# A change to a kernel

A Trainium2 kernel in Tile. Each change is traced through the code before it is run; then its result is given, and at the end why.

## The reference

~~~python
import math
import jax, jax.numpy as jnp
from jax import lax
import numpy as np
D_MODEL = 2048
BATCH = 1
SEQ = 256
DEPTH = 2
DEC_BATCH = 8
DEC_SEQ = 8
PAST_LEN = 2048
PAGE_SIZE = 128
GLA_HEADS = 4
GLA_KEY_DIM = D_MODEL // 2
GLA_VAL_DIM = D_MODEL
GLA_HEAD_K = GLA_KEY_DIM // GLA_HEADS
GLA_HEAD_V = GLA_VAL_DIM // GLA_HEADS
GLA_GATE_RANK = 16
GLA_GATE_TAU = 16.0
GLA_CHUNK = 64
GLA_IN_WIDTH = 2 * GLA_KEY_DIM + 2 * GLA_VAL_DIM + GLA_GATE_RANK
SG_WIDTH = D_MODEL
SG_GROUPS = 8
SG_GROUP_DIM = SG_WIDTH // SG_GROUPS
SG_CHUNK = 128
D_FF = 4 * D_MODEL
N_MIXERS = 2
N_GLA = (DEPTH + 1) // 2
N_SG = DEPTH // 2
DEEPNORM_ALPHA = (2.0 * DEPTH) ** 0.25
DEEPNORM_BETA = (8.0 * DEPTH) ** -0.25
LN_EPS = 1e-5
HEAD_NORM_EPS = 1e-6
kernel_name = "gla_gmlp_hybrid_deepnorm_step"
def layer_norm(x, g, b):
    xf = x.astype(jnp.float32)
    mu = jnp.mean(xf, axis=-1, keepdims=True)
    var = jnp.mean(jnp.square(xf - mu), axis=-1, keepdims=True)
    return ((xf - mu) * lax.rsqrt(var + LN_EPS) * g + b).astype(x.dtype)
def gla_chunked(q, k, v, log_a, s0):
    bsz, t, h, _ = q.shape
    dv = v.shape[-1]
    c = min(GLA_CHUNK, t)
    n = -(-t // c)
    pad = n * c - t
    def prep(a):
        a = jnp.pad(a.astype(jnp.float32), ((0, 0), (0, pad), (0, 0), (0, 0)))
        return a.reshape(bsz, n, c, h, a.shape[-1]).transpose(1, 0, 3, 2, 4)
    qc, kc, vc, gc = prep(q), prep(k), prep(v), prep(log_a)
    causal = jnp.tril(jnp.ones((c, c), dtype=bool))
    def step(s, inp):
        qi, ki, vi, gi = inp
        b = jnp.cumsum(gi, axis=-2)
        b_last = b[..., -1:, :]
        q_dec = qi * jnp.exp(b)
        k_inv = ki * jnp.exp(-b)
        k_to_end = ki * jnp.exp(b_last - b)
        scores = jnp.where(causal, jnp.einsum('bhtk,bhsk->bhts', q_dec, k_inv), 0.0)
        o = (jnp.einsum('bhtk,bhkv->bhtv', q_dec, s)
             + jnp.einsum('bhts,bhsv->bhtv', scores, vi))
        s_new = (jnp.exp(b_last[..., 0, :])[..., None] * s
                 + jnp.einsum('bhsk,bhsv->bhkv', k_to_end, vi))
        return s_new, o
    s_fin, o = lax.scan(step, s0.astype(jnp.float32), (qc, kc, vc, gc))
    o = o.transpose(1, 0, 3, 2, 4).reshape(bsz, n * c, h, dv)[:, :t]
    return o, s_fin
def gla_mixer(x, w_in, w_gate, b_gate, norm_g, w_out, s0):
    bsz, t, _ = x.shape
    proj = x @ w_in
    q, k, v, r, g_low = jnp.split(
        proj, [GLA_KEY_DIM, 2 * GLA_KEY_DIM, 2 * GLA_KEY_DIM + GLA_VAL_DIM,
               2 * GLA_KEY_DIM + 2 * GLA_VAL_DIM], axis=-1)
    q = q.reshape(bsz, t, GLA_HEADS, GLA_HEAD_K) * (GLA_HEAD_K ** -0.5)
    k = k.reshape(bsz, t, GLA_HEADS, GLA_HEAD_K)
    v = v.reshape(bsz, t, GLA_HEADS, GLA_HEAD_V)
    gate_logit = (g_low @ w_gate + b_gate).astype(jnp.float32)
    log_a = (jax.nn.log_sigmoid(gate_logit) / GLA_GATE_TAU).reshape(bsz, t, GLA_HEADS, GLA_HEAD_K)
    o, s_fin = gla_chunked(q, k, v, log_a, s0)
    o = o * lax.rsqrt(jnp.mean(jnp.square(o), axis=-1, keepdims=True) + HEAD_NORM_EPS) * norm_g
    o = o.reshape(bsz, t, GLA_VAL_DIM).astype(x.dtype) * jax.nn.silu(r)
    return o @ w_out, s_fin.astype(s0.dtype)
def sg_mixer(x, w_in, b_in, v_norm_g, v_norm_b, w_spatial, b_spatial, w_out):
    bsz, t, _ = x.shape
    z = jax.nn.gelu(x @ w_in + b_in, approximate=False)
    u, v = jnp.split(z, 2, axis=-1)
    v = layer_norm(v, v_norm_g, v_norm_b)
    n = -(-t // SG_CHUNK)
    pad = n * SG_CHUNK - t
    vp = jnp.pad(v, ((0, 0), (0, pad), (0, 0))).reshape(bsz, n, SG_CHUNK, SG_GROUPS, SG_GROUP_DIM)
    causal = jnp.tril(jnp.ones((SG_CHUNK, SG_CHUNK), dtype=bool))
    w_causal = jnp.where(causal, w_spatial, 0.0).astype(v.dtype)
    mixed = jnp.einsum('gts,bnsgd->bntgd', w_causal, vp) + b_spatial.T[:, :, None]
    mixed = mixed.reshape(bsz, n * SG_CHUNK, SG_WIDTH)[:, :t]
    return (u * mixed) @ w_out, v
def sq_relu_mlp(x, w1, w2):
    return jnp.square(jax.nn.relu(x @ w1)) @ w2
def setup_inputs(seed: int = 0) -> dict:
    key = jax.random.key(seed)
    ks = jax.random.split(key, 24)
    nrm = lambda k, shape, s: jax.random.normal(k, shape, jnp.float32) * s
    return {
        "x_prompt": nrm(ks[0], (BATCH, SEQ, D_MODEL), 1.0),
        "x_sample": nrm(ks[1], (DEC_BATCH, DEC_SEQ, D_MODEL), 1.0),
        "state_gla": nrm(ks[2], (N_GLA, DEC_BATCH, GLA_HEADS, GLA_HEAD_K, GLA_HEAD_V), 1.0),
        "gla_w_in": nrm(ks[3], (N_GLA, D_MODEL, GLA_IN_WIDTH), D_MODEL ** -0.5),
        "gla_w_gate": nrm(ks[4], (N_GLA, GLA_GATE_RANK, GLA_KEY_DIM), GLA_GATE_RANK ** -0.5),
        "gla_b_gate": nrm(ks[5], (N_GLA, GLA_KEY_DIM), 0.1),
        "gla_norm_g": 1.0 + nrm(ks[6], (N_GLA, GLA_HEADS, GLA_HEAD_V), 0.02),
        "gla_w_out": nrm(ks[7], (N_GLA, GLA_VAL_DIM, D_MODEL), GLA_VAL_DIM ** -0.5 * DEEPNORM_BETA),
        "sg_w_in": nrm(ks[8], (N_SG, D_MODEL, 2 * SG_WIDTH), D_MODEL ** -0.5),
        "sg_b_in": nrm(ks[9], (N_SG, 2 * SG_WIDTH), 0.02),
        "sg_v_norm_g": 1.0 + nrm(ks[10], (N_SG, SG_WIDTH), 0.02),
        "sg_v_norm_b": nrm(ks[11], (N_SG, SG_WIDTH), 0.02),
        "sg_w_spatial": nrm(ks[12], (N_SG, SG_GROUPS, SG_CHUNK, SG_CHUNK), SG_CHUNK ** -0.5),
        "sg_b_spatial": 1.0 + nrm(ks[13], (N_SG, SG_GROUPS, SG_CHUNK), 0.02),
        "sg_w_out": nrm(ks[14], (N_SG, SG_WIDTH, D_MODEL), SG_WIDTH ** -0.5 * DEEPNORM_BETA),
        "mlp_w1": nrm(ks[15], (DEPTH, D_MODEL, D_FF), D_MODEL ** -0.5),
        "mlp_w2": nrm(ks[16], (DEPTH, D_FF, D_MODEL), D_FF ** -0.5 * DEEPNORM_BETA),
        "ln1_g": 1.0 + nrm(ks[17], (DEPTH, D_MODEL), 0.02),
        "ln1_b": nrm(ks[18], (DEPTH, D_MODEL), 0.02),
        "ln2_g": 1.0 + nrm(ks[19], (DEPTH, D_MODEL), 0.02),
        "ln2_b": nrm(ks[20], (DEPTH, D_MODEL), 0.02),
    }
def reference(x_prompt, x_sample, state_gla, gla_w_in, gla_w_gate, gla_b_gate, gla_norm_g,
              gla_w_out, sg_w_in, sg_b_in, sg_v_norm_g, sg_v_norm_b, sg_w_spatial,
              sg_b_spatial, sg_w_out, mlp_w1, mlp_w2, ln1_g, ln1_b, ln2_g, ln2_b):
    def run(x, gla_state0):
        new_gla, new_v = [], []
        for i in range(DEPTH):
            j = i // N_MIXERS
            if i % N_MIXERS == 0:
                h, s = gla_mixer(x, gla_w_in[j], gla_w_gate[j], gla_b_gate[j], gla_norm_g[j],
                                 gla_w_out[j], gla_state0[j])
                new_gla.append(s)
            else:
                h, v_rows = sg_mixer(x, sg_w_in[j], sg_b_in[j], sg_v_norm_g[j], sg_v_norm_b[j],
                                     sg_w_spatial[j], sg_b_spatial[j], sg_w_out[j])
                new_v.append(v_rows)
            x = layer_norm(DEEPNORM_ALPHA * x + h, ln1_g[i], ln1_b[i])
            x = layer_norm(DEEPNORM_ALPHA * x + sq_relu_mlp(x, mlp_w1[i], mlp_w2[i]), ln2_g[i], ln2_b[i])
        return x, jnp.stack(new_gla), jnp.stack(new_v)
    zero_state = jnp.zeros((N_GLA, x_prompt.shape[0], GLA_HEADS, GLA_HEAD_K, GLA_HEAD_V), state_gla.dtype)
    y_prompt, new_state_gla_prompt, _ = run(x_prompt, zero_state)
    y_sample, new_state_gla_sample, new_sg_v_sample = run(x_sample, state_gla)
    return (y_prompt, y_sample, new_state_gla_prompt, new_state_gla_sample, new_sg_v_sample)
_drawn_inputs = setup_inputs
def setup_inputs(seed=0):
    import zlib
    import numpy as np
    out = dict(_drawn_inputs(seed))
    spreads = {}
    factors = {'gla_norm_g': 22.099, 'sg_v_norm_g': 8.079, 'sg_v_norm_b': 8.262, 'sg_b_spatial': 26.13}
    for name, (base, spread) in spreads.items():
        noise = np.random.default_rng([zlib.crc32(name.encode()), seed]).standard_normal(out[name].shape)
        drawn = base * np.exp(spread * noise) if base else spread * noise
        out[name] = __import__('jax').numpy.asarray(drawn.astype(out[name].dtype))
    for name, factor in factors.items():
        out[name] = (out[name] * factor).astype(out[name].dtype)
    return out
~~~

## The kernel

This version passes the check below. Parts that the changes do not touch are left out, as marked.

~~~python
from contextlib import ExitStack
import concourse.bass as bass
import concourse.tile as tile
from concourse import mybir
from concourse._compat import with_exitstack
from concourse.masks import make_identity
F32 = mybir.dt.float32
F32R = mybir.dt.float32r
I32 = mybir.dt.int32
BF16 = mybir.dt.bfloat16
AF = mybir.ActivationFunctionType
ALU = mybir.AluOpType
AX = mybir.AxisListType
P = 128
D = 2048
KT = D // P
TP = 256
DB, DS = 8, 8
T = TP + DB * DS
TW = T + 2
H = 4
DK, DV = 256, 512
CH = 64
# ... lines 24 to 28 left out
UK = 4
UN = 256
NU = KT // UK
# ... lines 32 to 36 left out
V_SB, V_SG, V_SBB = 152, 184, 200
V_N = 216
class Ring:
    def __init__(self, pool, tag):
        self.pool, self.tag, self.gap = pool, tag, False
    def part(self, p, name):
# ... lines 43 to 47 left out
class Side:
    def __init__(self, steps, units):
        self.steps, self.units = list(steps), units
# ... lines 51 to 58 left out
class Spread:
    def __init__(self, steps, units):
        self.steps, self.units, self.done, self.called = list(steps), units, 0, 0
# ... lines 62 to 71 left out
def step_kernel(ctx: ExitStack, tc: tile.TileContext, A):
    nc = tc.nc
    uid = [0]
    def nm(s):
        uid[0] += 1
        return f"{s}_{uid[0]}"
    cp = ctx.enter_context(tc.tile_pool(name="cp", bufs=1))
    big = ctx.enter_context(tc.tile_pool(name="big", bufs=1))
    wraw = ctx.enter_context(tc.tile_pool(name="wraw", bufs=3))
    wa = ctx.enter_context(tc.tile_pool(name="wa", bufs=4))
    mm = ctx.enter_context(tc.tile_pool(name="mm", bufs=4, space=bass.MemoryType.PSUM))
    gls = ExitStack()
    gl = gls.enter_context(tc.tile_pool(name="gl", bufs=4, space=bass.MemoryType.PSUM))
    mx = None
    rings = [Ring(wa, "a")]
    turn = [0]
# ... lines 88 to 93 stand in the diff
        return (mx if banks[0] > 3 else mm).tile([P, n], F32, tag="mm", name=nm("mm"), padded_shape=[P, 512])
    def gltile(n=512):
        return gl.tile([P, n], F32, tag="gl", name=nm("gl"), padded_shape=[P, 512])
    vec = cp.tile([P, V_N], F32, tag="vec", name="vec")
    nc.gpsimd.dma_start(vec[:], A["vec"])
    ident = cp.tile([P, P], F32, tag="ident", name="ident")
    make_identity(nc, ident[:])
    ones = cp.tile([P, P], F32, tag="ones", name="ones")
    nc.vector.memset(ones[:], 1.0)
    ones_r = cp.tile([P, P], F32R, tag="ones_r", name="ones_r")
    nc.vector.memset(ones_r[:].bitcast(F32), 1.0)
    eps_l = cp.tile([P, 1], F32, tag="epsl", name="eps_l")
    nc.vector.memset(eps_l[:], LN_EPS)
    eps_h = cp.tile([P, 1], F32, tag="epsh", name="eps_h")
    nc.vector.memset(eps_h[:], HEAD_EPS)
    ks_all = cp.tile([P, H, 2, DB * DS], F32, tag="ks", name="ks_all")
# ... lines 110 to 115 stand in the diff
    def unit(w, row0, q, col0, ring):
        raw = wraw.tile([P, UK, UN], F32, tag="raw", name=nm("raw"))
        src = w[row0 // (UK * P) + q, col0 // UN]
        hi = ring.part("h", nm("wh"))
        lo = ring.part("l", nm("wl"))
        units[0] += 1
        step = 2 if units[0] <= 2 else UK
        for k in range(0, UK, step):
            nc.sync.dma_start(raw[:, k : k + step, :], src[:, k : k + step, :])
        step = 1 if units[0] == 1 else step
        for k in range(0, UK, step):
            ks = slice(k, k + step)
            if units[0] == 1:
                before_unit(k)
            nc.scalar.copy(hi[:, ks, :], raw[:, ks, :])
            nc.vector.tensor_sub(lo[:, ks, :], raw[:, ks, :], hi[:, ks, :].bitcast(F32))
        newest[0] = hi
        return hi, lo
    def warm_up():
        ps = gltile(P)
        for _ in range(WARM):
            nc.tensor.matmul(ps[:], ones[:], ones[:], start=True, stop=True)
    def next_ring():
        turn[0] += 1
        return rings[turn[0] % 3 // 2 if len(rings) > 1 else 0]
    def mm3(ps, wh, wl, kk, n, rh, rl, k, c0, cn, first, last):
        s = slice(n * P, (n + 1) * P)
        x_h, x_l = rh[:, k, c0 : c0 + cn], rl[:, k, c0 : c0 + cn]
# ... lines 144 to 150 stand in the diff
                before(q)
# ... lines 152 to 162 stand in the diff
            evict(n, ps[n])
    def rsqrt(out, src, scale, eps, eps_t, pool):
        w = pool.tile([P, T], F32, tag="nw", name=nm("nw"), bufs=1)
        y = pool.tile([P, T], F32, tag="ny", name=nm("ny"), bufs=1)
        nc.scalar.activation(y[:], src, AF.Abs_reciprocal_sqrt, bias=eps_t[:], scale=scale)
        nc.vector.tensor_scalar(w[:], src, -0.5 * scale, -0.5 * eps, op0=ALU.mult, op1=ALU.add)
        nc.vector.tensor_mul(w[:], w[:], y[:])
        nc.vector.tensor_mul(w[:], w[:], y[:])
        nc.vector.scalar_tensor_tensor(out, w[:], 1.5, y[:], op0=ALU.add, op1=ALU.mult)
    lp = l2 = z = None
    w_in = A["gla_w_in"]
    C_Q, C_K, C_V, C_R = 0, H * DK, 2 * H * DK, 2 * H * DK + H * DV
    def bigtile(tag, dt, name, width=T):
        t = (lp if tag == "b1" else big).tile([P, BIG], dt, tag=tag, name=nm(name))
        start = LINE // 2 if width == T else 0
        return t[:, start : start + KT * width].rearrange("p (k t) -> p k t", t=width)
    def parts(pair, name, width=T):
        return bigtile(pair + "0", F32R, name + "h", width), bigtile(pair + "1", F32R, name + "l", width)
    xh, xl = parts("a", "x")
    o_all = bigtile("b0", F32, "o_all")
    gst = ExitStack()
    gp = gst.enter_context(tc.tile_pool(name="gp", bufs=1))
    g2 = gst.enter_context(tc.tile_pool(name="g2", bufs=2))
    g3 = gst.enter_context(tc.tile_pool(name="g3", bufs=4))
    xT = A["xT"].rearrange("(k p) t -> p k t", p=P)
    def x_in(q):
        raws = []
        for k in range(4 * q, 4 * q + 4, 2):
            raw = g3.tile([P, 2, DV], F32, tag="st", name=nm("xr"))
# ... lines 192 to 198 left out
        for i, raw in enumerate(x_in(q)):
# ... lines 200 to 208 left out
    mf = gp.tile([P, 10 * CH + 2 * TP + 2 * T], F32, tag="kqx", name="mf")[:, 0 : W0 + W1]
    nc.gpsimd.memset(mf, 1.0)
    for c0, w in ((0, W0), (W0, W1)):
        nc.gpsimd.affine_select(out=mf[:, c0 : c0 + w], in_=mf[:, c0 : c0 + w], compare_op=ALU.is_ge, fill=0.0,
                                base=0, pattern=[[1, w]], channel_multiplier=-1)
    mask_p = gp.tile([P, W0 + W1], I32, tag="maskp", name="mask_p")
    nc.vector.tensor_copy(mask_p[:], mf)
    ms = gp.tile([P, T], F32, tag="s1", name="ms")[:, 0 : 2 * DB * DS].rearrange("p (c b t) -> p c b t", c=2, t=DS)
    nc.gpsimd.memset(ms, 1.0)
    for c in range(2):
        m = ms[:, c]
        nc.gpsimd.affine_select(out=m, in_=m, compare_op=ALU.is_ge, fill=0.0, base=-DS * c,
                                pattern=[[-2 * DS, DB], [0, DS]], channel_multiplier=1)
        nc.gpsimd.affine_select(out=m, in_=m, compare_op=ALU.is_ge, fill=0.0, base=DS * c,
                                pattern=[[2 * DS, DB], [1, DS]], channel_multiplier=-1)
# ... lines 224 to 237 left out
    wgr = gp.tile([P, 2, TP], F32, tag="sq", name="wgr")[:, 0, :].rearrange("p (k n) -> p k n", n=16)
# ... lines 239 to 246 left out
    def low_gate():
        wgp = []
        for i in range(2):
            t = g3.tile([P, 2, DV], F32R, tag="st", name=nm("wgp"))
            v = t[:].rearrange("p a (b c) -> p (a b) c", c=P)
            nc.vector.memset(t[:].bitcast(F32), 0.0)
            ks = slice(8 * i, 8 * i + 8)
# ... lines 254 to 258 left out
        ps = gltile(T)
# ... lines 260 to 266 left out
    SO = A["o_state_s"]
# ... lines 268 to 273 left out
    def gather(dst, blk, q, queue=nc.gpsimd):
        n = blk.shape[1] // P
        src = blk.rearrange("p (n q f) -> p n q f", q=4, f=32)
        out = dst.rearrange("p (n i f) -> p n i f", i=4, f=32)
        for i in range(4):
            queue.dma_start(out[32 * q : 32 * (q + 1), :, i, :], src[32 * i : 32 * (i + 1), :, q, :])
    class Head:
        def __init__(hd, h):
            hd.h = h
            hd.eb, hd.ei, hd.ee = {}, {}, {}
        def tiles(hd):
            hd.qd = gp.tile([P, 2, T], F32, tag="qd", name=nm("qd"))
# ... lines 286 to 292 left out
            return gp.tile([P, 10 * CH + 2 * TP + 2 * T], F32, tag="kqx", name=nm(name))
# ... lines 294 to 351 left out
            return pool.tile([P, 4, TP], F32, tag=tag, name=nm("blk"))
# ... lines 353 to 362 left out
            kend = g2.tile([P, TP], F32, tag="vfm", name=nm("kend"), bufs=1)
# ... lines 364 to 369 left out
        def gather_k(hd, q):
            kb = hd.kb[:].rearrange("p a b -> p (a b)")
            gather(hd.ktp[:].rearrange("p k b f -> p (k b f)"), kb[:, 0 : 2 * TP], q, nc.sync if hd.h == H - 1 else nc.gpsimd)
# ... lines 373 to 440 left out
        def weigh(hd):
# ... lines 442 to 445 left out
        def finish(hd):
# ... lines 447 to 449 left out
        def prompt_scores(hd):
            pc = gltile(W0 + W1)
            for kt in range(2):
                for c in range(NCH):
                    rows = slice((c % 2) * CH, (c % 2 + 1) * CH)
                    d0 = c * CH if c < 2 else W0 + (c - 2) * CH
                    nc.tensor.matmul(pc[rows, d0 : d0 + CH], hd.kip[:, kt, c * CH : (c + 1) * CH],
                                     hd.qd[:, kt, c * CH : (c + 1) * CH], start=(kt == 0 and c < 2),
                                     stop=(kt == 1 and c == NCH - 1))
                    if c < NCH - 1:
                        w = (NCH - 1 - c) * CH
                        rhs = hd.qd[:, kt, TP - CH : TP] if c == 2 else hd.qx[:, kt, 3 * CH * c : 3 * CH * c + w]
                        nc.tensor.matmul(pc[rows, d0 + CH : d0 + CH + w], hd.kte[:, kt, c * CH : (c + 1) * CH], rhs,
                                         start=False, stop=(kt == 1 and c == 2))
            for r0, a, b in ((0, 0, W0 + W1), (CH, CH, W0), (CH, W0 + CH, W0 + W1)):
                rows = slice(r0, r0 + CH)
                nc.vector.copy_predicated(scp[rows, a:b], mask_p[rows, a:b], pc[rows, a:b])
        def prompt_o(hd, i):
            h = hd.h
            if i == 0:
                hd.s1 = gp.tile([P, T], F32, tag="s1", name=nm("s1"))
            s1 = hd.s1
            po = gltile()
            pv = po[:].rearrange("p (v t) -> p v t", t=TP)
            for v in range(2):
                vt = 2 * i + v
# ... lines 476 to 478 left out
            sq = gp.tile([P, 2, TP], F32, tag="sq", name=nm("sq"))
# ... lines 480 to 487 left out
                hd.S = g3.tile([P, 2, DV], F32, tag="st", name=nm("S"))
# ... lines 489 to 497 left out
        def sample_scores(hd):
            pc = gltile(DB * DS)
            for kt in range(2):
                ki = hd.kis[:, kt].rearrange("p b c t -> p (b c t)")
                nc.tensor.matmul(pc[:], ki, hd.qd[:, kt, TP:T], start=(kt == 0), stop=(kt == 1))
            nc.vector.copy_predicated(scs[:], mask_s[:].rearrange("p a b -> p (a b)"), pc[:])
            full = scs[:].rearrange("p (g j t) -> p g j t", g=2, j=4)
            hi = scst[:, :, :, 0, :]
            nc.scalar.copy(hi, full)
            nc.vector.tensor_sub(scst[:, :, :, 1, :], full, hi.bitcast(F32))
        def load(hd, n):
            g, kt, i = n // 4, n // 2 % 2, n % 2
            b = 4 * g + 2 * i
            hd.st[n] = g3.tile([P, 2, DV], F32, tag="st", name=nm("st"))
            nc.sync.dma_start(hd.st[n][:], S0[b : b + 2, hd.h, kt * P : (kt + 1) * P, :].rearrange("b p v -> p b v"))
        def split(hd, n):
            s = hd.st.pop(n)
            hd.sp[n] = sp = g3.tile([P, 3, 2, DV], BF16, tag="sp", name=nm("sp"))
            nc.scalar.copy(sp[:, 0], s[:])
            nc.vector.tensor_sub(s[:], s[:], sp[:, 0])
            nc.scalar.copy(sp[:, 1], s[:])
            nc.vector.tensor_sub(sp[:, 2], s[:], sp[:, 1])
            if n + 3 < 8:
                hd.load(n + 3)
# ... lines 522 to 525 left out
        def sample_group(hd):
            for kt in range(2):
                n = 4 * hd.g + 2 * kt
                sp = [hd.sp.pop(n), hd.sp.pop(n + 1)]
                for c in (2, 1, 0):
                    for j in range(4):
                        nc.tensor.matmul(hd.po[32 * j : 32 * (j + 1), :],
                                         qm[:, kt, 4 * hd.g + j].rearrange("p c t -> p (c t)"),
                                         sp[j // 2][:, c, j % 2, :], start=False, stop=(kt == 1 and c == 0))
        def sample_out(hd):
            h, g = hd.h, hd.g
            os_ = gp.tile([P, DV], F32, tag="sq", name=nm("os"))
            nc.scalar.copy(os_[:], hd.po[:])
            pt = gltile()
            for vt in range(4):
                nc.tensor.transpose(pt[:, vt * P : (vt + 1) * P], os_[:, vt * P : (vt + 1) * P], ident[:])
            pv = pt[:].rearrange("p (v j c t) -> p v j c t", v=4, j=4, c=4)
            o_s = o_all[:, 4 * h : 4 * h + 4, TP + 32 * g : TP + 32 * (g + 1)].rearrange("p v (j t) -> p v j t", t=DS)
            nc.scalar.copy(o_s, pv[:, :, :, 0, :])
# ... lines 545 to 561 stand in the diff
            rsqrt(hd.rs[:], pr[:], 1.0 / DV, HEAD_EPS, eps_h, gp)
        def begin_states(hd):
            hd.st, hd.sp, hd.g = {}, {}, 0
            for n in range(3):
                hd.load(n)
# ... lines 567 to 582 stand in the diff
            if hd.h < H - 1:
                n = hds[hd.h + 1]
# ... lines 585 to 590 stand in the diff
        gates = [hd.gate_logits, hd.gate_sums, hd.gate_decays]
        states = [lambda n=n: hd.split(n) for n in range(4)]
        if h == 0:
            side = Side([lambda: None, lambda: load_x(1), lambda: None, lambda: load_x(2), lambda: load_gates(),
                         lambda: load_x(3), low_gate, *gates], 4 * NU)
            hd.project_v(side)
            side.steps += [hd.begin_states, *states]
            hd.project_kq(side)
        else:
            hd.project_v(side)
            hd.project_kq(Side([*gates, *states[2:]], 2 * NU))
# ... lines 602 to 615 stand in the diff
        mx = ctx.enter_context(tc.tile_pool(name="mx", bufs=2, space=bass.MemoryType.PSUM))
        banks[0] = 3
        lp = ctx.enter_context(tc.tile_pool(name="lp", bufs=1))
        l2 = ctx.enter_context(tc.tile_pool(name="l2", bufs=2))
        wb = ctx.enter_context(tc.tile_pool(name="wb", bufs=2))
        rings.append(Ring(wb, "b"))
        wb.tile([P, LINE], F32, tag="fill", name="fill_b", bufs=1)
        z = lp.tile([P, KT, T], F32, tag="z", name="z")
        lp.tile([P, 3 * LINE // 4], F32, tag="fill", name="fill_l")
        for q in range(2):
            nc.gpsimd.dma_start(z[:, 8 * q : 8 * q + 8, :], xT[:, 8 * q : 8 * q + 8, :])
    class Norm:
        def __init__(self, src, vg, vb, raw=None, last=False):
            self.src, self.vg, self.vb, self.last = src, vg, vb, last
            self.A = lp.tile([P, T], F32, tag="stA", name=nm("stA"))
            self.Q = lp.tile([P, T], F32, tag="stQ", name=nm("stQ"))
            self.c = lp.tile([P, T], F32, tag="stc", name=nm("stc"))
            self.raw = None
            if raw is not None:
                self.raw = gh, gl_ = parts(raw, "dg", TW)
            if raw is not None and not last:
                for j, v in enumerate((vg, vb)):
                    one = slice(T + j, T + j + 1)
                    full = vec[:, v : v + KT].unsqueeze(2)
                    nc.scalar.copy(gh[:, :, one], full)
                    nc.vector.tensor_sub(gl_[:, :, one], full, gh[:, :, one].bitcast(F32))
# ... lines 642 to 645 left out
        def total(self, x):
            hi = l2.tile([P, T], F32R, tag="r", name=nm("hi"))
            lo = l2.tile([P, T], F32R, tag="f", name=nm("lo"))
# ... lines 649 to 673 left out
        def add(self, j):
# ... lines 675 to 692 left out
        def close(self, between=lambda: None):
# ... lines 694 to 700 left out
            rsqrt(self.rstd[:], m2[:], 1.0, LN_EPS, eps_l, l2)
        def apply(self, j, yh=None, yl=None):
            y = self.src[:, j, 0:T]
            t = l2.tile([P, T], F32, tag="t", name=nm("t"), bufs=3)
            nc.vector.tensor_add(t[:], self.nd[:], y)
            nc.vector.scalar_tensor_tensor(t[:], t[:], col(self.vg + j), self.rstd[:], op0=ALU.mult, op1=ALU.mult)
            if yh is not None:
                nc.scalar.activation(yh[:, j, 0:T], t[:], AF.Identity, bias=col(self.vb + j))
            nc.scalar.activation(y, t[:], AF.Identity, bias=col(self.vb + j))
            if yh is not None:
                nc.vector.tensor_sub(yl[:, j, 0:T], y, yh[:, j, 0:T].bitcast(F32))
        def correct(self, ps):
            wgb = l2.tile([P, 2], F32, tag="wgb", name=nm("wgb"), bufs=4)
            nc.scalar.copy(wgb[:], ps[:, T:TW])
            t = l2.tile([P, T], F32, tag="t", name=nm("t"), bufs=3)
# ... lines 716 to 728 stand in the diff
        def row(h, b, t):
            tag = ("vt", "vr")[t % 2]
            vt = l2.tile([P, 6, P], F32, tag=tag, name=nm("vr")) if t % 2 == 0 else l2.tile([P, 4, P], F32, tag=tag, name=nm("vr"))
            nc.gpsimd.dma_start(vt[:, 0:4, :], v_dram[h, b * DS + t].rearrange("(a f) -> a f", f=P).partition_broadcast(P))
            cur[h, b, t] = vt
        def begin(h, b):
            st = cur[h, b] = l2.tile([P, 2, DV], F32, tag="su", name=nm("su"))
            nc.gpsimd.dma_start(st[:], S0[b, h].rearrange("(k p) v -> p k v", p=P))
        def paced(values):
            t = l2.tile([P, 2], F32, tag="pace", name=nm("pace"))
            nc.scalar.copy(t[:], newest[0][:, 0, 0:2].bitcast(F32))
            nc.scalar.copy(t[:], values)
            return t
        def decay(h, b):
            st = cur[h, b]
# ... lines 744 to 746 left out
            for kt in range(2):
                nc.scalar.activation(st[:, kt, :], st[:, kt, :], AF.Identity, scale=d[:, kt : kt + 1])
        def token(h, b, t):
            st, vt = cur[h, b], cur[h, b, t]
            if t + 2 < DS:
                row(h, b, t + 2)
            v = vt[:, 0:4, :].rearrange("p a f -> p (a f)")
            k = paced(ks_all[:, h, :, b * DS + t])
            for kt in range(2):
# ... lines 756 to 762 stand in the diff
                for _ in range(8):
                    yield lambda: None
            yield lambda h=h, b=b: decay(h, b)
            for t in range(DS):
                yield lambda h=h, b=b, t=t: token(h, b, t)
                if t == 2 and i + 1 < len(todo):
                    yield lambda n=todo[i + 1]: begin(*n)
    def gemm_of(norm, out, w, col0, evict_raw, evict, later=None):
        yh, yl = parts(out, "y")
        norm.close()
        side = Side([lambda j=j: norm.apply(j, yh, yl) for j in range(KT)], 3 * NU)
        group(w, 0, (col0, col0 + UN), *norm.raw, evict_raw, side, width=TW)
        side.flush()
# ... lines 776 to 782 stand in the diff
            if j == 0:
                norm = Norm(z, vg, vb, raw, last)
            zj = z[:, j, :]
            if j < KT // 2:
                nc.vector.scalar_tensor_tensor(zj, zj, scale, ps[:], op0=ALU.mult, op1=ALU.add)
            else:
                nc.vector.tensor_add(zj, zj, ps[:])
            norm.add(j)
            if j == KT // 2 - 1:
# ... lines 792 to 798 stand in the diff
        NC_ = 4
        todo = [(h, b) for h in range(H) for b in range(DB)]
        half = len(todo) // 2
        up = Spread(updates(todo[i * half : (i + 1) * half]), ((2 * NC_ - 1) * (D // UN) - 2) * NU)
        for c in range(NC_):
            hs = []
            def sq_relu(j, x, r):
# ... lines 806 to 808 left out
                f = l2.tile([P, T], F32, tag="f", name=nm("f"))
                nc.vector.scalar_tensor_tensor(f[:], x, 0.0, r[:], op0=ALU.max, op1=ALU.mult)
                nc.scalar.copy(hh[:, j, 0:T], f[:])
                nc.vector.tensor_sub(hl[:, j, 0:T], f[:], hh[:, j, 0:T].bitcast(F32))
            def evict(j, ps):
                r = l2.tile([P, T], F32, tag="r", name=nm("r"))
                nc.scalar.activation(r[:], ps[:], AF.Relu)
                sq_relu(j, ps[:], r)
            def evict_raw(j, ps):
                t, wb_ = norm.correct(ps)
                r = l2.tile([P, T], F32, tag="r", name=nm("r"))
                nc.scalar.activation(r[:], t[:], AF.Relu, bias=wb_)
                sq_relu(j, r[:], r)
            if c == 0:
                yh, yl = gemm_of(norm, y_in, w1, 0, evict_raw, evict, up)
            else:
                gemm(w1, 0, c * D, yh, yl, evict, side=up)
            if c < NC_ - 1:
                def evz(j, ps, s=ALPHA if c == 0 else 1.0):
                    nc.vector.scalar_tensor_tensor(z[:, j, :], z[:, j, :], s, ps[:], op0=ALU.mult, op1=ALU.add)
# ... lines 829 to 862 stand in the diff
            v = bigtile("a0", F32, "v")
            nv = Norm(v, V_SG, V_SBB)
        vj = v[:, j, 0:T]
        nc.scalar.activation(vj, x, AF.Gelu, bias=bias)
        if j >= KT // 2:
            nc.vector.tensor_sub(vj, vj, nv.c[:])
        nv.add(j)
        if j == 3:
            spatial()
    def ev_v_raw(j, ps):
        t, wb_ = norm.correct(ps)
        bias = l2.tile([P, 1], F32, tag="bias", name=nm("bias"))
        nc.vector.tensor_add(bias[:], wb_, col(V_SB + KT + j))
        put_v(j, t[:], bias[:])
# ... lines 877 to 934 stand in the diff
    ph, pl = yh, yl
    def split_p(ks):
        for k in ks:
            nc.scalar.copy(ph[:, k, 0:T], v[:, k, 0:T])
            nc.vector.tensor_sub(pl[:, k, 0:T], v[:, k, 0:T], ph[:, k, 0:T].bitcast(F32))
    def before_last(q):
        if q:
            split_p(range(UK * (q - 1), UK * q))
    gemm(A["sg_w_in"], 0, 0, yh, yl, ev_u, side=side, before_last=before_last)
    split_p(range(UK * (NU - 1), KT))
    norm = residual_gemm(A["sg_w_out"], ph, pl, 0, ALPHA, V_L1G + KT, V_L1B + KT, "a", quad=True)
    norm = mlp(1, norm, "b", "a", V_L2G + KT, V_L2B + KT, "b", last=True)
    on_pool = (5, 9)
    dh, dl = norm.raw
    ps = {}
# ... lines 950 to 953 left out
        ps[j] = mmtile()
# ... lines 955 to 966 left out
    m_pool = l2.tile([P, T], F32, tag="vt", name="m_pool")
# ... lines 968 to 986 left out
def kernel(**inputs):
# ... lines 988 to 992 left out
    def cols(*vs):
# ... lines 994 to 1026 left out
    A = {k: nc.dram_tensor(k, a.shape, F32, kind="ExternalInput").ap() for k, a in arrays.items()}
    A.update({k: nc.dram_tensor(k, s, F32, kind="ExternalOutput").ap() for k, s in outs.items()})
# ... lines 1029 to 1039 left out
~~~

## The check

Each version is built for the chip and then run in the instruction-level simulator with its race detector on. The run must end, and the outputs must be finite and agree with the reference within bounds. A version can fail by a data race, a semaphore race, a deadlock, NaN or inf, wrong values, a read of memory that it has not written, or a refusal by the build. The simulator fills memory that was never written with NaN and refuses most reads of bytes that still belong to an earlier tile. Tile gives a tile its slot at its first write; tiles of one tag take their slots in the order in which the code first writes them, while other ready work may be reordered; a deadlock over slots is found when the kernel is built.

## Change 1, to the kernel above

~~~diff
--- before.py
+++ after.py
@@ -88,6 +88,10 @@
     banks = [0]
     units = [0]
     newest = [None]
+    sent = [None]
+    def behind(i, j):
+        tc.add_manual_dep(getattr(i, "ins", i), getattr(j, "ins", j).name,
+                          mybir.DependencyInfo(mybir.DependencyClass.NoSync, mybir.DependencyReason.DATA), reason="order")
     def mmtile(n=T):
         if mx is not None:
             banks[0] = (banks[0] + 1) % 6
@@ -110,6 +114,7 @@
     dec_all = cp.tile([P, H, 2, NCH + DB], F32, tag="dec", name="dec_all")
     cp.tile([P, LINE - 8 - 32], F32, tag="fill", name="fill")
     dr = ctx.enter_context(tc.tile_pool(name="dr", bufs=1, space=bass.MemoryType.DRAM))
+    w_dram = dr.tile([DS, 8, DS], F32, tag="w", name="w_dram")
     v_dram = dr.tile([H, DB * DS, DV], F32, tag="v", name="v_dram")
     def col(c):
         return vec[:, c : c + 1]
@@ -144,7 +149,7 @@
         nc.tensor.matmul(ps, wl[:, kk, s], x_h, start=first, stop=False)
         nc.tensor.matmul(ps, wh[:, kk, s], x_l, start=False, stop=False)
         nc.tensor.matmul(ps, wh[:, kk, s], x_h, start=False, stop=last)
-    def group(w, row0, cols, rh, rl, evict, side=None, width=T, before=None, by_k=False):
+    def group(w, row0, cols, rh, rl, evict, side=None, width=T, before=None, ahead=None):
         ps = [mmtile(width) for _ in range(2 * len(cols))]
         for q in range(NU):
             if before is not None:
@@ -152,11 +157,12 @@
             for i, c in enumerate(cols):
                 wh, wl = unit(w, row0, q, c, next_ring())
                 nk = [(n, kk) for n in range(2) for kk in range(UK)]
-                if by_k and q == 0 and i == 0:
+                if ahead is not None and q == 0 and i == 0:
                     nk.sort(key=lambda x: x[1])
                 for n, kk in nk:
                     k = q * UK + kk
-                    mm3(ps[2 * i + n][:], wh, wl, kk, n, rh, rl, k, 0, width, k == 0, k == KT - 1)
+                    r = ahead if ahead is not None and q == 0 else (rh, rl)
+                    mm3(ps[2 * i + n][:], wh, wl, kk, n, *r, k, 0, width, k == 0, k == KT - 1)
                 if side is not None:
                     side()
         for n in range(2 * len(cols)):
@@ -545,17 +551,34 @@
             for c in (1, 2):
                 nc.vector.tensor_add(o_s, o_s, pv[:, :, :, c, :])
             hd.g += 1
+        def turn_out(hd):
+            tb = gp.tile([P, DV], F32, tag="sq", name=nm("tb"))
+            for i in range(2):
+                nc.vector.transpose(tb[:, i * TP : (i + 1) * TP], hd.po[:, i * TP : (i + 1) * TP])
+            tb = tb[:].rearrange("p (v i c t) -> p i v c t", v=4, i=4, c=4)
+            ot = g2.tile([P, 2, P], F32, tag="vfm", name=nm("ot"), bufs=1)
+            sent = ot[:, 0, :].rearrange("p (i v t) -> p i v t", i=4, v=4)
+            hd.got = ot[:, 1, :].rearrange("p (j v t) -> p j v t", j=4, v=4)
+            nc.vector.tensor_add(sent, tb[:, :, :, 0, :], tb[:, :, :, 1, :])
+            nc.vector.tensor_add(sent, sent, tb[:, :, :, 2, :])
+            for i in range(4):
+                for j in range(4):
+                    nc.gpsimd.dma_start(hd.got[32 * i : 32 * (i + 1), j], sent[32 * j : 32 * (j + 1), i])
+            hd.g += 1
+        def place_out(hd):
+            o_s = o_all[:, 4 * hd.h : 4 * hd.h + 4, TP : TP + 4 * DS].rearrange("p v (j t) -> p v j t", t=DS)
+            nc.scalar.copy(o_s, hd.got.rearrange("p j v t -> p v j t"))
         def sums(hd):
             s1 = hd.s1
             o_s = o_all[:, 4 * hd.h : 4 * hd.h + 4, TP:T]
             sq = g2.tile([P, 4, DB * DS], F32, tag="vfm", name=nm("sq"), bufs=1)
             nc.scalar.activation(sq[:], o_s, AF.Square)
             nc.vector.tensor_reduce(s1[:, TP:T], sq[:].rearrange("p v t -> p t v"), axis=AX.X, op=ALU.add)
-            hi = gp.tile([P, T], F32R, tag="nw", name=nm("s1h"))
-            lo = gp.tile([P, T], F32R, tag="ny", name=nm("s1l"))
+            pr = gltile(T)
+            hi = gp.tile([P, T], F32R, tag="nw", name=nm("s1h"), bufs=1)
+            lo = gp.tile([P, T], F32R, tag="ny", name=nm("s1l"), bufs=1)
             nc.scalar.copy(hi[:], s1[:])
             nc.vector.tensor_sub(lo[:], s1[:], hi[:].bitcast(F32))
-            pr = gltile(T)
             nc.tensor.matmul(pr[:], ones_r[:], lo[:], start=True, stop=False)
             nc.tensor.matmul(pr[:], ones_r[:], hi[:], start=False, stop=True)
             hd.rs = gp.tile([P, T], F32, tag="rs", name=nm("rs"))
@@ -567,16 +590,17 @@
         def steps(hd):
             def split(n, also=lambda: None):
                 return lambda: (also(), hd.split(n))
-            yield hd.sample_scores
-            yield lambda: (hd.prompt_scores(), hd.gather_k(0))
+            last = hd.h == H - 1
+            yield lambda: None
+            yield lambda: (hd.sample_scores(), hd.prompt_scores(), hd.gather_k(0))
             yield lambda: (hd.prompt_o(0), hd.prompt_o(1), hd.sample_first(), hd.sample_group(), hd.gather_k(1))
             yield split(4, lambda: hd.gather_k(2))
-            yield split(5, lambda: (hd.sample_out(), hd.gather_k(3)))
+            yield split(5, lambda: (last and hd.sample_out(), hd.gather_k(3)))
             yield split(6)
-            yield split(7)
+            yield split(7, lambda: last or hd.turn_out())
             yield hd.split_kv
             yield lambda: (hd.prompt_state(0), hd.prompt_state(1), hd.sample_first(), hd.sample_group())
-            yield hd.sample_out
+            yield (lambda: (hd.place_out(), hd.sample_out())) if not last else lambda: (split_early(hd), hd.sample_out())
             yield hd.sums
             yield hd.weigh if hd.h < H - 1 else hd.finish
             yield hd.finish if hd.h < H - 1 else hd.weigh
@@ -585,6 +609,23 @@
                 yield n.begin_states
                 yield lambda: n.split(0)
                 yield lambda: n.split(1)
+    early = {}
+    def split_o(k, o_h, o_l):
+        nc.scalar.copy(o_h, o_all[:, k, 0:T])
+        nc.vector.tensor_sub(o_l, o_all[:, k, 0:T], o_h.bitcast(F32))
+    def split_early(hd):
+        t = gp.tile([P, 10 * CH + 2 * TP + 2 * T], F32R, tag="kqx", name=nm("early"))
+        early[0], early[1] = ((t[:, 2 * k * T : (2 * k + 1) * T], t[:, (2 * k + 1) * T : (2 * k + 2) * T]) for k in range(2))
+        t = gp.tile([P, 2, T], F32R, tag="qd", name=nm("early"))
+        early[2] = t[:, 0, :], t[:, 1, :]
+        for k in early:
+            split_o(k, *early[k])
+    class Early:
+        def __init__(self, full, part):
+            self.full, self.part = full, part
+        def __getitem__(self, at):
+            p, k, c = at
+            return early[k][self.part][p, c] if k in early else self.full[at]
     hds = [Head(h) for h in range(H)]
     warm_up()
     for h, hd in enumerate(hds):
@@ -602,14 +643,13 @@
         side = Side(hd.steps(), 2 * NU + (2 * NU if h < H - 1 else 2))
         hd.project_r(side)
     oh, ol = parts("a", "o")
-    def split_o(ks):
+    def split_rest(ks):
         for k in ks:
-            nc.scalar.copy(oh[:, k, 0:T], o_all[:, k, 0:T])
-            nc.vector.tensor_sub(ol[:, k, 0:T], o_all[:, k, 0:T], oh[:, k, 0:T].bitcast(F32))
+            split_o(k, oh[:, k, 0:T], ol[:, k, 0:T])
     def second_half():
         nonlocal lp, l2, z, gl, mx
         side.flush()
-        split_o(range(4 * (H - 1), 4 * H))
+        split_rest(range(4 * (H - 1), 4 * H))
         gst.close()
         gls.close()
         gl = ctx.enter_context(tc.tile_pool(name="gs", bufs=2, space=bass.MemoryType.PSUM))
@@ -716,13 +756,13 @@
             nc.vector.scalar_tensor_tensor(t[:], self.nd[:], wgb[:, 0:1], ps[:, 0:T], op0=ALU.mult, op1=ALU.add)
             nc.vector.tensor_mul(t[:], t[:], self.rstd[:])
             return t, wgb[:, 1:2]
-    def gemm(w, row0, col0, rh, rl, evict, quad=False, side=None, before=None, before_last=None):
+    def gemm(w, row0, col0, rh, rl, evict, quad=False, side=None, before=None, before_last=None, ahead=None):
         i = 0
         while i < D // UN:
             n2 = 2 if quad and i == 0 else 1
             group(w, row0, [col0 + (i + m) * UN for m in range(n2)], rh, rl,
                   lambda n, ps, i=i: evict(2 * i + n, ps), side, before=before if i == 0 else before_last if i == D // UN - 1 else None,
-                  by_k=before is not None and i == 0)
+                  ahead=ahead if i == 0 else None)
             i += n2
     def updates(todo):
         cur = {}
@@ -756,7 +796,7 @@
                 nc.vector.scalar_tensor_tensor(st[:, kt, :], v, k[:, kt : kt + 1], st[:, kt, :],
                                                op0=ALU.mult, op1=ALU.add)
             if t == DS - 1:
-                nc.gpsimd.dma_start(SO[b, h].rearrange("(k p) v -> p k v", p=P), st[:])
+                sent[0] = nc.gpsimd.dma_start(SO[b, h].rearrange("(k p) v -> p k v", p=P), st[:])
         begin(*todo[0])
         for i, (h, b) in enumerate(todo):
             if i == 0:
@@ -776,7 +816,7 @@
         for i in range(2, D // UN):
             group(w, 0, (col0 + i * UN,), yh, yl, lambda n, ps, i=i: evict(2 * i + n, ps), later)
         return yh, yl
-    def residual_gemm(w, rh, rl, row0, scale, vg, vb, raw, quad=False, side=None, before=None, last=False):
+    def residual_gemm(w, rh, rl, row0, scale, vg, vb, raw, quad=False, side=None, before=None, last=False, ahead=None):
         norm = None
         def evict(j, ps):
             nonlocal norm
@@ -792,7 +832,7 @@
                 for i in range(KT // 2, KT):
                     zi = z[:, i, :]
                     nc.vector.scalar_tensor_tensor(zi, zi, scale, norm.c[:], op0=ALU.mult, op1=ALU.subtract)
-        gemm(w, row0, 0, rh, rl, evict, quad, side, before)
+        gemm(w, row0, 0, rh, rl, evict, quad, side, before, ahead=ahead)
         return norm
     def mlp(i, norm, y_in, h_in, vg, vb, raw, last=False):
         w1, w2 = A["mlp_w1"][i], A["mlp_w2"][i]
@@ -829,34 +869,36 @@
                 gemm(w2, c * D, 0, *hs, evz, side=up)
             else:
                 up.flush()
+                if last:
+                    behind(nc.gpsimd.drain(), sent[0])
                 return residual_gemm(w2, *hs, c * D, 1.0, vg, vb, raw, last=last)
     def before(q):
         if q == NU - 1:
             second_half()
         else:
-            split_o(range(UK * q, UK * (q + 1)))
+            split_rest(range(len(early) if q == 0 else UK * q, UK * (q + 1)))
+            if q == NU - 2:
+                split_rest(early)
     norm = residual_gemm(A["gla_w_out"], oh, ol, 0, ALPHA, V_L1G, V_L1B, "b", quad=True,
-                         side=side, before=before)
+                         side=side, before=before, ahead=(Early(oh, 0), Early(ol, 1)))
     norm = mlp(0, norm, "a", "b", V_L2G, V_L2B, "a")
-    nv = v = wsT = bb = wss = u_st = vb = None
+    nv = v = wsT = bb = w8 = u_st = vb = None
     def spatial():
-        nonlocal wsT, bb, wss, u_st, vb
+        nonlocal wsT, bb, w8, u_st, vb
         bs = bigtile("a1", F32, "bsp", TW).rearrange("p k t -> p (k t)")
         wsT = bs[:, 0 : 8 * P].rearrange("p (g t) -> p g t", g=8)
         bb = bs[:, 8 * P : 16 * P].rearrange("p (g t) -> p g t", g=8)
-        wss = bs[:, 16 * P : 20 * P].rearrange("p (g t) -> p g t", g=8)
+        w8 = bs[:, 16 * P : 20 * P].rearrange("p (s g t) -> p s g t", s=DS, g=8)
         u_st = bs[:, 20 * P : 20 * P + 5 * T].rearrange("p (g t) -> p g t", g=5)
-        vb = bs[:, 20 * P + 5 * T : 26 * P + 5 * T].rearrange("p (j t) -> p j t", j=2)
+        vb = bs[:, 20 * P + 5 * T : 24 * P + 5 * T].rearrange("p (j t) -> p j t", j=2)
         nc.gpsimd.dma_start(wsT, A["sg_wT"])
         nc.gpsimd.affine_select(out=wsT, in_=wsT, compare_op=ALU.is_ge, fill=0.0, base=0,
                                 pattern=[[0, 8], [1, P]], channel_multiplier=-1)
         nc.gpsimd.dma_start(bb, A["sg_bs"].partition_broadcast(P))
-        nc.vector.memset(wss, 0.0)
-        for b in range(DB):
-            nc.gpsimd.dma_start(wss[DS * b : DS * (b + 1), :, DS * b : DS * (b + 1)],
-                                A["sg_wT"][0:DS, :, 0:DS])
-        nc.gpsimd.affine_select(out=wss, in_=wss, compare_op=ALU.is_ge, fill=0.0, base=0,
-                                pattern=[[0, 8], [1, 64]], channel_multiplier=-1)
+        nc.gpsimd.dma_start(w_dram[:], A["sg_wT"][0:DS, :, 0:DS])
+        nc.gpsimd.dma_start(w8, w_dram[:].rearrange("s g t -> (s g t)").partition_broadcast(P).rearrange("p (s g t) -> p s g t", s=DS, g=8))
+        nc.gpsimd.affine_select(out=w8, in_=w8, compare_op=ALU.is_ge, fill=0.0, base=0,
+                                pattern=[[-1, DS], [0, 8], [1, DS]], channel_multiplier=0)
     def put_v(j, x, bias):
         nonlocal v, nv
         if j == 0:
@@ -877,58 +919,59 @@
     yh, yl = gemm_of(norm, "b", A["sg_w_in"], D, ev_v_raw, lambda j, ps: put_v(j, ps[:], col(V_SB + KT + j)))
     nv.close()
     oV = A["o_vT"].rearrange("(k p) t -> p k t", p=P)
-    nc.vector.memset(vb[:, :, T:], 0.0)
     vts = {}
     MOVED = range(2, KT, 2)
     def mix2(j0):
         blk = vb
         if j0 % 4 == 0 and j0 in MOVED:
-            blk = l2.tile([P, 2, DV], F32, tag="su", name=nm("vb")).rearrange("p a b -> p (a b)")[:, 0 : 6 * P].rearrange("p (j t) -> p j t", j=2)
-            nc.gpsimd.memset(blk[:, :, T:], 0.0)
+            blk = l2.tile([P, 2, DV], F32, tag="su", name=nm("vb")).rearrange("p a b -> p (a b)")[:, 0 : 2 * TP].rearrange("p (j t) -> p j t", j=2)
         for j in range(j0, j0 + 2):
             nv.apply(j)
             if j0 in MOVED:
-                nc.vector.transpose(blk[:, j - j0, 0:T], v[:, j, 0:T])
+                nc.vector.transpose(blk[:, j - j0, :], v[:, j, 0:TP])
         nc.gpsimd.dma_start(oV[:, j0 : j0 + 2, :], v[:, j0 : j0 + 2, TP:T])
-        vts[j0] = l2.tile([P, 6, P], F32, tag="vt", name=nm("vt"))
+        vts[j0] = l2.tile([P, 6, P], F32, tag="vt", name=nm("vt"))[:, 0:4, :]
         if j0 in MOVED:
             for q in range(4):
-                gather(vts[j0][:].rearrange("p n f -> p (n f)"), blk.rearrange("p j t -> p (j t)"), q,
-                       nc.sync if q % 2 else nc.gpsimd)
+                gather(vts[j0].rearrange("p n f -> p (n f)"), blk.rearrange("p j t -> p (j t)"), q, nc.sync if q % 2 else nc.gpsimd)
+        for j in range(j0, j0 + 2):
+            weigh_sample(j)
     def by_pe(j):
-        pt = gltile(3 * P)
-        nc.vector.memset(pt[64:P, 2 * P :], 0.0)
-        for i in range(3):
-            c = slice(i * P, min((i + 1) * P, T))
-            nc.tensor.transpose(pt[0 : c.stop - c.start, i * P : (i + 1) * P], v[:, j, c], ident[:])
-        nc.scalar.copy(vts[j - j % 2][:, 3 * (j % 2) : 3 * (j % 2) + 3, :], pt[:].rearrange("p (b f) -> p b f", f=P))
-    def mix(j):
+        pt = gltile(TP)
+        for i in range(2):
+            nc.tensor.transpose(pt[:, i * P : (i + 1) * P], v[:, j, i * P : (i + 1) * P], ident[:])
+        nc.scalar.copy(vts[j - j % 2][:, 2 * (j % 2) : 2 * (j % 2) + 2, :], pt[:].rearrange("p (b f) -> p b f", f=P))
+    prods = {}
+    def weigh_sample(j):
         g = j // 2
-        if j - j % 2 not in MOVED:
-            by_pe(j)
-        vt = vts[j // 2 * 2][:, 3 * (j % 2) : 3 * (j % 2) + 3, :]
-        pm = gltile(T)
-        for blk in range(2):
-            nc.tensor.matmul(pm[:, blk * P : (blk + 1) * P], vt[:, blk, :], wsT[:, g, :], start=True, stop=True)
-        nc.tensor.matmul(pm[:, TP:T], vt[:, 2, :], wss[:, g, :], start=True, stop=True)
-        return pm, g
-    def mixed(j, pm, g):
-        for blk in range(2):
-            nc.vector.tensor_add(v[:, j, blk * P : (blk + 1) * P], pm[:, blk * P : (blk + 1) * P], bb[:, g, :])
-        nc.vector.tensor_add(
-            v[:, j, TP:T].rearrange("p (b t) -> p b t", t=DS),
-            pm[:, TP:T].rearrange("p (b t) -> p b t", t=DS),
-            bb[:, g : g + 1, 0:DS].to_broadcast([P, DB, DS]),
-        )
+        prods[j] = l2.tile([P, 4, P], F32, tag="vr", name=nm("prod"))[:].rearrange("p a f -> p (a f)").rearrange("p (b t s) -> p b t s", b=DB, t=DS)
+        nc.gpsimd.tensor_mul(prods[j], v[:, j, TP:T].rearrange("p (b s) -> p b s", s=DS).unsqueeze(2).to_broadcast([P, DB, DS, DS]),
+                             w8[:, :, g, :].rearrange("p s t -> p t s").unsqueeze(1).to_broadcast([P, DB, DS, DS]))
+    def mix_sample(j):
+        vs = v[:, j, TP:T].rearrange("p (b t) -> p b t", t=DS)
+        nc.vector.tensor_reduce(vs, prods.pop(j), axis=AX.X, op=ALU.add)
+        nc.gpsimd.tensor_add(vs, vs, bb[:, j // 2 : j // 2 + 1, 0:DS].to_broadcast([P, DB, DS]))
     def ev_u(j, ps):
         u = u_st[:, j % 5, :]
         nc.scalar.activation(u, ps[:], AF.Gelu, bias=col(V_SB + j))
         nc.vector.tensor_mul(v[:, j, 0:T], v[:, j, 0:T], u)
     def mix_pair(j0):
-        for j, pm, g in [(j, *mix(j)) for j in (j0, j0 + 1)]:
-            mixed(j, pm, g)
+        g = j0 // 2
+        pm = gltile()
+        for j in (j0, j0 + 1):
+            if j0 not in MOVED:
+                by_pe(j)
+            for blk in range(2):
+                n = 2 * (j - j0) + blk
+                nc.tensor.matmul(pm[:, n * P : (n + 1) * P], vts[j0][:, n, :], wsT[:, g, :], start=True, stop=True)
+        for j in (j0, j0 + 1):
+            nc.vector.tensor_add(v[:, j, 0:TP].rearrange("p (b t) -> p b t", t=P),
+                                 pm[:, (j - j0) * TP : (j - j0 + 1) * TP].rearrange("p (b t) -> p b t", t=P),
+                                 bb[:, g : g + 1, :].to_broadcast([P, 2, P]))
+        for j in (j0, j0 + 1):
+            mix_sample(j)
     steps = [lambda: None] * (8 * NU)
-    for j, (n, m) in enumerate(((0, 2), (1, 6), (4, 9), (7, 12), (10, 15), (13, 18), (16, 21), (19, 24))):
+    for j, (n, m) in enumerate(((0, 3), (2, 6), (5, 9), (8, 12), (11, 15), (14, 18), (17, 21), (20, 24))):
         steps[n] = lambda j=j: mix2(2 * j)
         steps[m] = lambda j=j: mix_pair(2 * j)
     side = Side(steps, 8 * NU)
~~~

### Trace

1. Hunks in the diff's order.
   - `sent`, `behind`: a list cell and a manual edge helper.
   - `w_dram`: DRAM tile [8, 8, 8], tag "w".
   - `group`: `by_k` becomes `ahead`, an alternative moving operand for `q == 0`.
   - `turn_out`, `place_out`: tags "sq" and "vfm", PSUM `hd.po`, 16 DMAs. `sums`: the `pr` line moves, `bufs=1` added.
   - `steps`: reordered. `split_early`, `Early`: tags "kqx", "qd".
   - `split_rest`, `gemm`, `residual_gemm`: plumbing. `token` stores a DMA handle; `mlp` adds a gpsimd drain.
   - `before`: starts at `len(early)`, and splits the early rows again at `q == 2`.
   - `spatial`: `wss` becomes `w8`. `mix2`, `by_pe`, `mix_pair`: four blocks instead of six. `weigh_sample`, `mix_sample`: tag "vr". New (n, m) table.

2. `behind(nc.gpsimd.drain(), sent[0])`. Is there a handle, and which way does the edge point? `up.flush()` precedes it, so the last `token` with t == 7 has set `sent[0]`. The call passes the drain first and the DMA's name second. The described form for queuing behind an instruction also takes its edge from the later instruction to the earlier one. Both are on the gpsimd queue and the DMA is traced first, so no cycle arises in either program or edge order. NoSync asks for no data ordering, and none rests on it. Whether the builder takes `drain()` inside Tile is not shown; it remains a small residue.

3. `group` with `ahead`. For `i == 0`, `q == 0`, `r` is `(Early(oh, 0), Early(ol, 1))`. `mm3` indexes `rh[:, k, c0 : c0 + cn]`, so `at` is (slice, k, slice), and `early[k][part][p, c]` is a [128, 320] view. Key 3 falls to `oh[:, 3, ...]`. For other callers `ahead` is None and the code is as before; the old `by_k` held in the same single call.

4. Is `early` filled in time? The last head has 13 steps over `2 * NU + 2` = 10 calls, of which two are left for the gemm. The `Side` body is left out; a proportional pace gives at least 10 steps after 8 calls, and `split_early` is the tenth. If it came later, `before(0)` would split rows 0..3 into `oh`, which holds equal values, so either pace is correct. Normally `before(0)` splits range(3, 4), `before(1)` 4..7, `before(2)` 8..11 plus keys 0, 1, 2, and `second_half` 12..15. Every `oh` row is written before group 1 reads it, and group 0 at q = 1..3 reads rows 4..15 only.

5. Early tiles: the "kqx" tile has 10·64 + 512 + 640 = 1792 columns, and keys 0 and 1 use 4·320 = 1280. "qd" holds key 2. The generator is unpacked before `t` is rebound. `o_all` rows 0..2 belong to head 0, whose steps end long before. Could the last head still read its own "kqx" or "qd"? The printed readers are `prompt_scores` and `sample_scores` at step 2; the remaining users are left out, as are `finish` and `weigh`. A later reader would delay the early write through its release, and nothing shown makes that reader wait on `early`. `gst.close()` comes at q == 3, after the q == 0 matmuls are traced.

6. `turn_out`. `hd.po` row 32j + 8c + t, column 128v + 32i + f goes by 32×32 blocks to `tb[32j + f, 128v + 32i + 8c + t]`. The rearrangement (v i c t) with t = 8 matches. `sent[32j + f, i, v, t]` sums c = 0, 1, 2, as `sample_out` does. The DMA gives `got[32i + f, j, v, t]`, so the partition is the feature within v. `place_out` writes `o_all[:, 4h + v, 256 + 8j + t]`, the old g = 0 target. VectorE may read fp32 PSUM, and `tb` is SBUF. All 16 (i, j) pairs are covered, so `got` is wholly written.

7. Does `hd.po` survive, and is "vfm" safe? `turn_out` runs at step index 6, before the second `sample_first` at index 8. `hd.g` becomes 1 there, so `sample_out` at index 9 takes group 1. The earlier heads have 16 steps and 16 calls. `place_out` at index 9 is in the next head's `project_v`, on its second unit; a four-unit group cannot have evicted yet. `sums` takes "vfm" at index 10, after `got` is read. The method holding `kend` is left out; a write in between would only wait for `place_out`, which needs just the DMAs and `o_all`. For the last head, `sample_out` still serves both groups. `tb` ("sq") is read only by the two adds.

8. `sums`: `pr` gets its bank at its first matmul, so moving the line alters nothing; `gp` already has one buffer.

9. `w8`. The source block is (s, g, t), copied to DRAM and broadcast as 512 floats, which is exactly `16 * P : 20 * P`. The select keeps t − s ≥ 0, the old triangle. Tile orders the read of `w_dram` after its write. `vb` is now 2·256 = 512 = 4·128 columns, matching `20 * P + 5 * T : 24 * P + 5 * T`.

10. `mix2`. `gather` takes n = 512 / 128 = 4, and the destination is the [128, 512] view. Block n = 2(j − j0) + blk matches `mix_pair` and `by_pe`. The "su" slice is 2·256. The transposes fill all 512 columns, so the removed memsets leave no unwritten byte. Four single start matmuls share one bank on disjoint columns; the Trainium skill's PSUM page says `first_mm` clears bits, not data, so earlier blocks stay.

11. `weigh_sample`. prod[b, t, s] = v[b, s]·w8[s, g, t], with three free dims and everything in SBUF, so GpSimd may run it. The reduce over s gives [b, t]; `bb` is then added by t. This equals the old matmul plus bias. The raw-v output DMA reads `v[..., TP:T]` before `mix_sample` overwrites it, a tracked WAR.

12. "vr" has two slots. `mix2(0)` at step 0 fills both. `mix2(2)` at step 2 wants two more, while `mix_pair(0)` frees them at step 3, later in code. Is this a deadlock? The product for j = 2 waits for the reduce of j = 0. That reduce needs prod 0 and the output DMA, and does not depend on prod 2. `mix_pair(0)`'s own work needs "vt" and "gs" only. "vt" first writes go vts[2] (step 2), vts[0] (step 3): two slots; vts[4] at step 5 reuses vts[0]'s, read out at step 3. In "gs", order pt0, pm, pt1 works: pt1 takes pt0's bank after its copy. So ready work passes the blocked multiply, and the same one-step lag repeats at 5/6 up to 20/21.

13. Deadlines: m = 3, 6, 9, 12, 15, 18, 21, 24 against evictions after calls 3, 7, 11, 15, 19, 23, 27, 31. At m = 3 the step runs inside call 3, before `evict`, so `ev_u(0)` multiplies mixed values. The last pair has seven calls to spare.

14. Nothing found fails. The riskiest new access is the product write into a "vr" slot still held at step 2; `nc.vector.tensor_reduce(vs, prods.pop(j), ...)` closes it, as it depends on nothing behind that write. The residues are the drain in the builder and the left-out users of "kqx", "qd" and "vfm". The forecast is a pass.

Verdict before the run: it passes the check (chance of passing: 80 in 100).

### Result

The version passed the check. It also gave the right result on a Trainium2 chip.

## Why change 1 passed

A near version gave wrong values:

~~~text
output 0 (1, 256, 2048): relative error 3.730e-01 (under 2e-2 is asked for); farthest at (0, 139, 295): -0.24054673314094543 for 1.771582841873169
output 1 (8, 8, 2048): relative error 3.797e-01 (under 2e-2 is asked for); farthest at (1, 3, 1180): -2.2432808876037598 for -0.06398811936378479
output 2 (1, 1, 4, 256, 512): relative error 2.433e-06 (under 2e-2 is asked for); farthest at (0, 0, 3, 236, 40): 5.145939350128174 for 5.146007537841797
output 3 (1, 8, 4, 256, 512): relative error 1.730e-06 (under 2e-2 is asked for); farthest at (0, 4, 3, 40, 331): -15.91765308380127 for -15.917729377746582
[cut]
~~~

From that version to this one (the hunks that bear on the fault; 11 others are left out):

~~~diff
--- before.py
+++ after.py
@@ -927,5 +972,5 @@
             mix_sample(j)
     steps = [lambda: None] * (8 * NU)
-    for j, (n, m) in enumerate(((0, 2), (2, 6), (5, 9), (8, 12), (11, 15), (14, 18), (17, 21), (20, 24))):
+    for j, (n, m) in enumerate(((0, 3), (2, 6), (5, 9), (8, 12), (11, 15), (14, 18), (17, 21), (20, 24))):
         steps[n] = lambda j=j: mix2(2 * j)
         steps[m] = lambda j=j: mix_pair(2 * j)
~~~

The easiest place to break is the schedule table. `steps` is a plain list, and `steps[n] = lambda j=j: mix2(2 * j)` and `steps[m] = lambda j=j: mix_pair(2 * j)` assign by index, so a later assignment silently replaces an earlier one. In the version that passed, n takes 0, 2, 5, 8, 11, 14, 17, 20 and m takes 3, 6, 9, 12, 15, 18, 21, 24. All sixteen differ, so every pair gets both calls.

The near version starts `((0, 2), (2, 6), ...`. There j = 0 puts `mix_pair(0)` at index 2, and j = 1 then puts `mix2(2)` at the same index. `mix_pair(0)` is never called, so rows 0 and 1 of `v` stay normalized but unmixed, and `ev_u` multiplies them as they are. One of the eight groups is wrong, for prompt and sample alike.

That fits the message: outputs 0 and 1 are off by 3.730e-01 and 3.797e-01, while outputs 2 and 3, the states, agree to about 2e-06. No run isolates this entry from the other differing lines (not run), but the overwrite follows from the printed code. The kernel before the change began `(0, 2), (1, 6), (4, 9)`, also free of repeats. The rule comes from the code: one list index holds one step.

The trace in hindsight. Step 13 came closest: it lists every m and checks each against its eviction, and step 12 places `mix2(2)` at 2 and `mix_pair(0)` at 3, but neither tests whether any n equals an m. The collision that broke the near version was therefore not closed as a question, though the numbers copied there are distinct. Steps 4, 5, 7 and 13 lean on left-out bodies (`Side`, `finish`, `weigh`, the projections), mostly marked as such. The result settles, for this build and simulator run, the doubt of step 2 about `nc.gpsimd.drain()` and the slot waits of steps 5, 7 and 12.

To carry over. When a change renumbers a table whose entries are stored by index into one list, check that all indices of both kinds are distinct, besides checking each against its deadline.
